# A change to a kernel

A Trainium2 kernel in Tile for eight cores. Each change is traced through the code before it is run; then its result is given, and at the end why.

## The inputs

From the reference program:

~~~python
D_MODEL = 2048
BATCH = 1
SEQ = 256
DEPTH = 1
MIX_WIDTH = D_MODEL
ATTN_HEAD_DIM = 128
ATTN_WIDTH = MIX_WIDTH // 2
ATTN_HEADS = ATTN_WIDTH // ATTN_HEAD_DIM
MOBA_BLOCK = 256
MOBA_TOPK = 3
MOBA_QCHUNK = 32
REL_BUCKETS = 32
REL_MAX_DIST = 128
SSM_WIDTH = MIX_WIDTH - ATTN_WIDTH
SSM_HEAD_DIM = 64
SSM_HEADS = SSM_WIDTH // SSM_HEAD_DIM
SSM_GROUPS = 2
SSM_HEADS_PER_GROUP = SSM_HEADS // SSM_GROUPS
SSM_STATE = 128
SSM_CONV = 4
SSM_CHUNK = 128
SSM_CONV_CH = SSM_WIDTH + 2 * SSM_GROUPS * SSM_STATE
IN_COLS = 3 * ATTN_WIDTH + SSM_WIDTH + SSM_CONV_CH + SSM_HEADS
FFN_HIDDEN = 256 * (-(-8 * D_MODEL // (3 * 256)))
FFN_CONV = 3
NORM_EPS = 1e-6
NEG = -1e30
kernel_name = 'hybrid_moba_ssd_convffn'
_drawn_inputs = setup_float32
def setup_float32(seed: int = 0) -> dict:
    key = jax.random.key(0)
    ks = jax.random.split(key, 18)
    f32 = jnp.float32
    def normal(k, shape, scale):
        return jax.random.normal(k, shape, f32) * scale
    def gain(k, width):
        return 1.0 + normal(k, (DEPTH, width), 0.02)
    x = normal(ks[0], (BATCH, SEQ, D_MODEL), 1.0)
    rel_bias = normal(ks[1], (REL_BUCKETS, ATTN_HEADS), 0.5)
    ln_mix_pre = gain(ks[2], D_MODEL)
    w_in = normal(ks[3], (DEPTH, D_MODEL, IN_COLS), D_MODEL ** -0.5)
    ssm_conv_w = normal(ks[4], (DEPTH, SSM_CONV, SSM_CONV_CH), SSM_CONV ** -0.5)
    ssm_conv_b = normal(ks[5], (DEPTH, SSM_CONV_CH), 0.02)
    dt0 = jnp.exp(jax.random.uniform(ks[6], (DEPTH, SSM_HEADS), f32, math.log(1e-3), math.log(1e-1)))
    dt_bias = dt0 + jnp.log(-jnp.expm1(-dt0))
    a_log = jnp.log(jax.random.uniform(ks[7], (DEPTH, SSM_HEADS), f32, 1.0, 16.0))
    d_skip = 1.0 + normal(ks[8], (DEPTH, SSM_HEADS), 0.1)
    ssm_norm_w = gain(ks[9], SSM_WIDTH)
    w_out = normal(ks[10], (DEPTH, MIX_WIDTH, D_MODEL), MIX_WIDTH ** -0.5)
    ln_mix_post = gain(ks[11], D_MODEL)
    ln_ffn_pre = gain(ks[12], D_MODEL)
    w_ffn_up = normal(ks[13], (DEPTH, D_MODEL, 2 * FFN_HIDDEN), D_MODEL ** -0.5)
    ffn_conv_w = normal(ks[14], (DEPTH, FFN_CONV, 2 * FFN_HIDDEN), FFN_CONV ** -0.5)
    ffn_conv_b = normal(ks[15], (DEPTH, 2 * FFN_HIDDEN), 0.02)
    w_ffn_down = normal(ks[16], (DEPTH, FFN_HIDDEN, D_MODEL), FFN_HIDDEN ** -0.5)
    ln_ffn_post = gain(ks[17], D_MODEL)
    return {'x': x, 'rel_bias': rel_bias, 'ln_mix_pre': ln_mix_pre, 'w_in': w_in,
            'ssm_conv_w': ssm_conv_w, 'ssm_conv_b': ssm_conv_b, 'dt_bias': dt_bias, 'a_log': a_log,
            'd_skip': d_skip, 'ssm_norm_w': ssm_norm_w, 'w_out': w_out, 'ln_mix_post': ln_mix_post,
            'ln_ffn_pre': ln_ffn_pre, 'w_ffn_up': w_ffn_up, 'ffn_conv_w': ffn_conv_w,
            'ffn_conv_b': ffn_conv_b, 'w_ffn_down': w_ffn_down, 'ln_ffn_post': ln_ffn_post}
def setup_float32(seed=0):
    import zlib
    import numpy as np
    out = dict(_drawn_inputs(seed))
    spreads = {}
    factors = {'ssm_norm_w': 3.671,
     'ln_mix_post': 3.532,
     'ln_ffn_pre': 3.511,
     'ffn_conv_b': 3.477,
     'ln_ffn_post': 4.892}
    for name, (base, spread) in spreads.items():
        noise = np.random.default_rng([zlib.crc32(name.encode()), seed]).standard_normal(out[name].shape)
        drawn = base * np.exp(spread * noise) if base else spread * noise
        out[name] = jnp.asarray(drawn.astype(out[name].dtype))
    for name, factor in factors.items():
        out[name] = (out[name] * factor).astype(out[name].dtype)
    return out
def setup_inputs():
    return {k: jnp.asarray(v).astype(jnp.bfloat16) for k, v in setup_float32(0).items()}
~~~

## The kernel

This version passes the check below.

~~~python
import math
import numpy as np
import ml_dtypes
import concourse.bass as bass
from concourse import mybir
from concourse.replica_groups import get_hbm_peer
BF = mybir.dt.bfloat16
F32 = mybir.dt.float32
AF = mybir.ActivationFunctionType
ALU = mybir.AluOpType
AX = mybir.AxisListType
A8 = ("core_a", "core_b", "hbm")
EPS = 1e-6
NEG = -1e30
RT = math.sqrt(2048.0)
RG = math.sqrt(512.0)
ALL = [list(range(8))]
def input_shard_spec():
    return {
        "w_out": (None, None, A8),
        "w_ffn_down": (None, None, A8),
        "ln_mix_post": (None, A8),
        "ln_ffn_post": (None, A8),
        "rel_bias": (None, A8),
        "dt_bias": (None, A8),
        "a_log": (None, A8),
        "d_skip": (None, A8),
        "ssm_norm_w": (None, A8),
    }
def _bucket_onehot():
    e = np.zeros((33, 512), np.float32)
    for i in range(511):
        rel = 255 - i
        if rel < 0:
            e[32, i] = 1.0
            continue
        if rel < 16:
            b = rel
        else:
            v = np.float32(math.log(np.float32(rel) / np.float32(16))) / np.float32(math.log(8.0)) * np.float32(16)
            b = min(16 + int(v), 31)
        e[b, i] = 1.0
    e[32, 511] = 1.0
    return e.astype(ml_dtypes.bfloat16)
def _consts():
    r = np.arange(128)
    ident = np.eye(128, dtype=np.float32)
    mask = np.where(r[None, :] < r[:, None], np.float32(NEG), np.float32(0))
    u = (r[:, None] <= r[None, :]).astype(np.float32)
    lst = (r[:, None] > r[None, :]).astype(np.float32)
    ca = np.concatenate([ident, mask], axis=1).astype(ml_dtypes.bfloat16)
    cb = np.concatenate([u, lst], axis=1).astype(ml_dtypes.bfloat16)
    return ca, cb
def kernel(tc, ins, outs):
    nc = tc.nc
    out = outs[0][0]
    x = ins["x"][0]
    w_in = ins["w_in"][0]
    w_out = ins["w_out"][0]
    w_up = ins["w_ffn_up"][0]
    w_dn = ins["w_ffn_down"][0]
    ca_np, cb_np = _consts()
    ca_d = nc.inline_tensor(ca_np, name="ca")
    cb_d = nc.inline_tensor(cb_np, name="cb")
    e_d = nc.inline_tensor(_bucket_onehot(), name="onehot")
    bias_d = nc.dram_tensor("bias_scr", [128, 512], BF)
    sp = nc.sync
    ET = mybir.EngineType
    pid = sp.snap(sp.partition_id())
    pidg = nc.gpsimd.snap(nc.gpsimd.partition_id())
    V, S, T, G = nc.vector, nc.scalar, nc.tensor, nc.gpsimd
    pidV = V.snap(V.partition_id())
    parV = V.snap(pidV % 2)
    parS = S.snap(S.partition_id() % 2)
    parT = T.snap(T.partition_id() % 2)
    SYNC = mybir.DependencyInfo(mybir.DependencyClass.Sync, mybir.DependencyReason.DATA)
    def mm(o, l, r, start, stop):
        return T.matmul(o, l, r, start=start, stop=stop, skip_group_check=True)
    def exchange(dst, src, t, **kw):
        with tc.collective(replica_groups=ALL, shared_outs=[dst], sems=1, stream=f"h{t}") as cc:
            (rs,) = cc.sems
            inc = cc.remote_dma_broadcast_einops(dst, src, remote_sem=rs, **kw)
            cc.wait_inc(rs, inc, acquire=[dst])
    def pair_exchange(rx, tx, name):
        with tc.collective(replica_groups=ALL, shared_outs=[rx[:]], sems=1, stream=name) as cc:
            for arm in tc.SwitchCoreId([ET.Pool], n=128):
                peer = get_hbm_peer(arm.pa)
                cc.remote_dma(
                    rx[:], tx[:], remote_sem=cc.sems[0], pid=peer.peer_pid, routing_id=peer.peer_routing_id, dma_engine_mask=peer.peer_dma_mask
                )
            cc.wait_inc(cc.sems[0], 16, acquire=[rx[:]])
    def together(*gens):
        gens = list(gens)
        while gens:
            for g in list(gens):
                if next(g, 1):
                    gens.remove(g)
    with tc.sbuf_pool(name="W", bufs=1) as W, tc.psum_pool(name="acc", bufs=5) as PA, tc.psum_pool(
        name="ps", bufs=3
    ) as PS, tc.manual_schedule(engines={ET.PE, ET.Activation, ET.DVE, ET.SP, ET.Pool}):
        keep = [tc.sbuf_pool(name=f"U{n}", bufs=n) for n in (2, 4, 7)]
        R2, R4, R7 = (p.__enter__() for p in keep)
        early = tc.sbuf_pool(name="E", bufs=1)
        E = early.__enter__()
        xt = E.tile([128, 2, 1024], BF, name="xt")
        wi = W.tile([128, 5, 8, 256], BF, name="wi")
        wbc = E.tile([128, 8, 2, 128], BF, name="wbc")
        wdt = E.tile([128, 8, 4], BF, name="wdt")
        xT = E.tile([128, 8, 256], BF, name="xT")
        junk = E.tile([128, 1024], BF, name="junk")
        wo = W.tile([128, 16, 256], BF, name="wo")
        wu = W.tile([128, 16, 2, 704], BF, name="wu")
        xf = W.tile([128, 2, 2048], BF, name="xf")
        ca = W.tile([128, 256], BF, name="ca_s")
        cb = E.tile([128, 256], BF, name="cb_s")
        cf = W.tile([128, 384], F32, name="cf_s")
        ones = W.tile([128, 256], BF, name="ones")
        eoh = E.tile([33, 512], BF, name="eoh")
        idb, maskn = ca[:, 0:128], ca[:, 128:256]
        idf, uf, lstf = cf[:, 0:128], cf[:, 128:256], cf[:, 256:384]
        mhalf = W.tile([128, 8], F32, name="mhalf")
        def rsqrt(dst, src):
            G.tensor_tensor(dst, src, mhalf[:, 0 : src.shape[1]], ALU.pow)
        xv = x.rearrange("(t p) d -> p t d", p=128)
        wv = w_in[bass.ds((pid % 2) * 1024, 1024), :].rearrange("(kb p) c -> p kb c", p=128)
        lnr = E.tile([8, 128], BF, name="lnr")
        nwr = W.tile([1, 128], BF, name="nwr")
        sp.dma_start(out=ca[:], in_=ca_d[:, :])
        for t in range(2):
            sp.dma_start(out=xt[:, t, :], in_=xv[:, t, bass.ds((pid % 2) * 1024, 1024)])
        sp.dma_start(out=lnr[:], in_=ins["ln_mix_pre"][0].rearrange("(kb p) -> kb p", p=128)[bass.ds((pid % 2) * 8, 8), :])
        def wseg(s):
            return sp.dma_start(out=wi[:, s, :, :], in_=wv[:, :, bass.ds((pid // 2) * 256 + 1024 * s, 256)])
        wseg(4)
        for g in range(2):
            sp.dma_start(out=wbc[:, :, g, :], in_=wv[:, :, bass.ds((pid // 4) * 128 + 5120 + 256 * g, 128)])
        sp.dma_start(out=wdt[:], in_=wv[:, :, bass.ds((pid // 2) * 4 + 5632, 4)])
        sp.dma_start(out=eoh[:], in_=e_d[:, :])
        sp.dma_start(out=cb[:], in_=cb_d[:, :])
        sp.dma_start(out=nwr[:], in_=ins["ssm_norm_w"][:, :])
        wseg(0)
        wseg(1)
        def warm(n):
            w = PA.tile([128, 256], F32, tag="acc")
            for i in range(n):
                mm(w[:], ones[:, 0:128], ones[:], i == 0, i == n - 1)
        def held(dma, *deps):
            for d in deps:
                tc.add_manual_dep(dma.ins, d.ins.name, SYNC, reason="hold the load back")
            return dma
        relb = W.tile([33, 1], BF, name="relb")
        V.memset(relb[:], NEG)
        V.memset(ones[:], 1.0)
        V.memset(mhalf[:], -0.5)
        dtb = W.tile([128, 2], BF, name="dtb")
        alg = W.tile([128, 2], BF, name="alg")
        dsk = W.tile([128, 2], BF, name="dsk")
        cw = E.tile([4, 3, 128], BF, name="cw")
        cbr = E.tile([1, 3, 128], BF, name="cbr")
        G.dma_start(out=alg[:], in_=ins["a_log"][0:1, :].to_broadcast([128, 2]))
        G.dma_start(out=dtb[:], in_=ins["dt_bias"][0:1, :].to_broadcast([128, 2]))
        G.dma_start(out=dsk[:], in_=ins["d_skip"][0:1, :].to_broadcast([128, 2]))
        G.dma_start(out=relb[0:32, :], in_=ins["rel_bias"][:, :])
        cwv = ins["ssm_conv_w"][0][:, 1024:1536].rearrange("k (g c) -> k g c", g=2)
        cbv = ins["ssm_conv_b"][:, 1024:1536].rearrange("k (g c) -> k g c", g=2)
        G.dma_start(out=cw[:, 0, :], in_=ins["ssm_conv_w"][0][:, bass.ds(pidg * 128, 128)])
        G.dma_start(out=cw[:, 1:3, :], in_=cwv[:, :, bass.ds((pidg // 4) * 128, 128)])
        G.dma_start(out=cbr[:, 0, :], in_=ins["ssm_conv_b"][:, bass.ds(pidg * 128, 128)])
        G.dma_start(out=cbr[:, 1:3, :], in_=cbv[:, :, bass.ds((pidg // 4) * 128, 128)])
        warm(18)
        early_r = tc.sbuf_pool(name="RE", bufs=3)
        R = early_r.__enter__()
        tx1 = E.tile([128, 396], F32, name="tx1f")
        tx2 = E.tile([128, 2, 128], BF, name="tx2")
        tx3 = E.tile([128, 2, 128], BF, name="tx3")
        tx4 = E.tile([128, 4, 128], BF, name="tx4")
        rx1 = E.tile([128, 396], F32, name="rx1")
        rx2 = E.tile([128, 2, 128], BF, name="rx2")
        rx3 = E.tile([128, 2, 128], BF, name="rx3")
        rx4 = E.tile([128, 4, 128], BF, name="rx4")
        tx1b = tx1[:, 0:384].bitcast(BF).rearrange("p (g f) -> p g f", g=3)
        rx1b = rx1[:, 0:384].bitcast(BF).rearrange("p (g f) -> p g f", g=3)
        raw = E.tile([128, 3, 260], BF, name="raw")
        scr = W.tile([1, 4], F32, name="scr")
        ssq0 = W.tile([128, 2], F32, name="ssq0")
        lnc = W.tile([128, 8], F32, name="lnc")
        V.memset(tx1[:, 384:396], 0.0)
        V.memset(raw[:, :, 0:3], 0.0)
        V.memset(scr[:], 0.0)
        for t in range(2):
            S.activation(junk[:], xt[:, t, :], AF.Square, accum_out=ssq0[:, t : t + 1])
        for kb in range(8):
            tp = PA.tile([128, 256], BF, tag="acc")
            for t in range(2):
                T.transpose(tp[:, 128 * t : 128 * t + 128], xt[:, t, 128 * kb : 128 * kb + 128], idb)
            if kb == 0:
                lnp = PS.tile([128, 8], BF, tag="ps")
                T.transpose(lnp[:], lnr[:], idb[0:8, 0:8])
                V.tensor_scalar(lnc[:], lnp[:], RT, None, ALU.mult)
            if kb in (3, 6):
                S.activation(xT[:, kb, :], tp[:], AF.Copy, scale=lnc[:, kb : kb + 1])
            else:
                V.tensor_scalar(xT[:, kb, :], tp[:], lnc[:, kb : kb + 1], None, ALU.mult)
        V.tensor_scalar(ssq0[:], ssq0[:], 1024 * EPS, None, ALU.add)
        V.tensor_copy(tx1[:, 384:386], ssq0[:])
        V.tensor_copy(xf[:, :, bass.ds(parV * 1024, 1024)], xt[:])
        aneg = W.tile([128, 2], F32, name="aneg")
        S.activation(aneg[:], alg[:], AF.Exp)
        S.activation(scr[:, 0:1], scr[:, 1:2], AF.Softplus)
        def proj(s):
            ps = PA.tile([128, 2, 256], F32, tag="acc")
            for h in range(2):
                for kb in range(8):
                    mm(ps[:, h, :], wi[:, s, kb, 128 * h : 128 * h + 128], xT[:, kb, :], h + kb == 0, kb == 7)
            return ps
        V.tensor_copy(cf[:, 128:384], cb[:])
        V.tensor_copy(cf[:, 0:128], idb)
        xs_ps = proj(4)
        S.activation(tx1b[:, 0:1, :], xs_ps[:, bass.ds(1 - parS, 1), :], AF.Copy)
        bc_ps = PA.tile([128, 2, 256], F32, tag="acc")
        for g in range(2):
            for kb in range(8):
                mm(bc_ps[:, g, :], wbc[:, kb, g, :], xT[:, kb, :], g + kb == 0, kb == 7)
        S.activation(tx1b[:, 1:3, :], bc_ps[:], AF.Copy)
        dt_ps = PS.tile([128, 2, 2, 2], F32, tag="ps")
        for t in range(2):
            for kb in range(8):
                mm(dt_ps[:, t, :, :].rearrange("p a b -> p (a b)"), xT[:, kb, 128 * t : 128 * t + 128], wdt[:, kb, :], kb == 0, kb == 7)
        dt_own = E.tile([128, 2, 2], F32, name="dt_own")
        V.tensor_copy(tx1[:, 386:390].rearrange("p (a o b) -> p a o b", a=2, o=1), dt_ps[:, :, bass.ds(1 - parV, 1), :])
        last1 = V.tensor_copy(dt_own[:].unsqueeze(2), dt_ps[:, :, bass.ds(parV, 1), :])
        pair_exchange(rx1, tx1, "p1")
        held(wseg(3), last1)
        wseg(2)
        cwp = PS.tile([128, 4, 4], BF, tag="ps")
        for g in range(3):
            T.transpose(cwp[:, g, :], cw[0:4, g, :], idb[0:4, 0:4])
        T.transpose(cwp[:, 3, 0:1], nwr[:], idb[0:1, 0:1])
        rlb = E.tile([33, 128], BF, name="rlb")
        V.tensor_copy(rlb[:], relb[:].to_broadcast([33, 128]))
        bp = PS.tile([128, 512], F32, tag="ps")
        mm(bp[:], rlb[:], eoh[:], True, True)
        brow = E.tile([128, 512], BF, name="brow")
        S.activation(brow[:], bp[:], AF.Copy)
        cwc = E.tile([128, 3, 4], F32, name="cwc")
        V.tensor_scalar(cwc[:], cwp[:, 0:3, :], 0.5, None, ALU.mult)
        nwc = W.tile([128, 1], F32, name="nwc")
        V.tensor_scalar(nwc[:], cwp[:, 3, 0:1], RG, None, ALU.mult)
        diag = E.tile([128, 12, 128], BF, name="diag")
        for g in range(3):
            for k in range(4):
                if g == 0:
                    S.activation(diag[:, 4 * g + k, :], idb, AF.Copy, scale=cwc[:, g, k : k + 1])
                else:
                    V.tensor_scalar(diag[:, 4 * g + k, :], idb, cwc[:, g, k : k + 1], None, ALU.mult)
        sp.dma_start(out=bias_d[:, :], in_=brow[:])
        fw = W.tile([4, 2, 704], BF, name="fw")
        for s in range(2):
            sp.dma_start(out=fw[0:3, s, :], in_=ins["ffn_conv_w"][0][:, bass.ds(pid * 704 + 5632 * s, 704)])
            sp.dma_start(out=fw[3:4, s, :], in_=ins["ffn_conv_b"][:, bass.ds(pid * 704 + 5632 * s, 704)])
        lnB = E.tile([128, 2, 256], BF, name="lnB")
        for i, n in enumerate(("ln_mix_post", "ln_ffn_post")):
            sp.dma_start(out=lnB[:, i, :], in_=ins[n][0:1, :].to_broadcast([128, 256]))
        lnr16 = W.tile([16, 128], BF, name="lnr16")
        sp.dma_start(out=lnr16[:], in_=ins["ln_ffn_pre"][0].rearrange("(kb p) -> kb p", p=128))
        bias = E.tile([128, 2, 256], BF, name="bias")
        bt = bias_d[:, :]
        def own(ps, rx):
            mm(ps[:, bass.ds(parT, 1), :].squeeze(1), idb, rx, False, True)
        r0 = W.tile([128, 2], F32, name="r0")
        r0s = W.tile([128, 2], F32, name="r0s")
        ssx = W.tile([128, 2], F32, name="ssx")
        dtr = W.tile([128, 2, 2], F32, name="dtr")
        dt = W.tile([128, 2, 2], F32, name="dt")
        dA = W.tile([128, 2, 2], F32, name="dA")
        qT = E.tile([128, 256], BF, name="qT")
        kT = E.tile([128, 256], BF, name="kT")
        vt = E.tile([128, 2, 128], BF, name="vt")
        zs = E.tile([128, 256], F32, name="zs")
        gz = E.tile([128, 256], F32, name="gz")
        thz = E.tile([128, 256], F32, name="thz")
        xbc = E.tile([128, 3, 256], BF, name="xbc")
        xdt = E.tile([128, 2, 2, 64], BF, name="xdt")
        ccol = W.tile([128, 8], F32, name="ccol")
        cbh = E.tile([1, 3, 128], BF, name="cbh")
        dskf = W.tile([128, 1], F32, name="dskf")
        loads, K4 = [], (0, 4, 8, 12)
        def paced(dma, depth, *deps):
            loads.append(held(dma, *deps, *(loads[-depth : len(loads) - depth + 1] if len(loads) >= depth else [])))
        def load_wo(k, *deps):
            wov = w_out.rearrange("(kb p) c -> p kb c", p=128)
            paced(sp.dma_start(out=wo[:, k : k + 4, :], in_=wov[:, k : k + 4, :]), 3, *deps)
        V.tensor_tensor(ssx[:], ssq0[:], rx1[:, 384:386], ALU.add)
        rsqrt(r0[:], ssx[:])
        V.tensor_tensor(dt_own[:], dt_own[:], rx1[:, 386:390].rearrange("p (a b) -> p a b", a=2), ALU.add)
        qk = [PA.tile([128, 2, 2, 128], F32, tag="acc", name="qk0")]
        zv = []
        def head_proj(ps, i, s, h, t, kbs=range(8)):
            for kb in kbs:
                mm(ps[:, i, h, :], wi[:, s, kb, 128 * h : 128 * h + 128], xT[:, kb, 128 * t : 128 * t + 128], i + h + kb == 0, False)
        def v_proj(ps, t, kbs=range(8)):
            for kb in kbs:
                mm(ps[:, 1].rearrange("p a b -> p (a b)"), xT[:, kb, 128 * t : 128 * t + 128], wi[:, 2, kb, :], False, kb == 7)
        def tx_copy(tx, ps):
            return S.activation(tx.unsqueeze(2), ps[:, :, bass.ds(1 - parS, 1), :], AF.Copy)
        head_proj(qk[0], 0, 0, 0, 0)
        head_proj(qk[0], 0, 0, 1, 0)
        head_proj(qk[0], 1, 1, 0, 0)
        head_proj(qk[0], 1, 1, 1, 0)
        r0p = PS.tile([128, 256], F32, tag="ps")
        for t in range(2):
            mm(r0p[:, 128 * t : 128 * t + 128], r0[:, t : t + 1].to_broadcast([128, 128]), idf, True, True)
        own(xs_ps, rx1b[:, 0, :])
        for g in range(2):
            mm(bc_ps[:, g, :], idb, rx1b[:, 1 + g, :], False, True)
        for t in range(2):
            V.scalar_tensor_tensor(dtr[:, t, :], dt_own[:, t, :], r0[:, t : t + 1], dtb[:], ALU.mult, ALU.add)
        V.tensor_scalar(cbh[:], cbr[:], 0.5, None, ALU.mult)
        V.tensor_scalar(aneg[:], aneg[:], -1.0, None, ALU.mult)
        last2 = tx_copy(tx2[:], qk[0])
        pair_exchange(rx2, tx2, "p2")
        r0row = E.tile([128, 256], F32, name="r0row")
        S.activation(r0row[:], r0p[:], AF.Copy)
        load_wo(0, last2)
        load_wo(4)
        for t in range(2):
            src = bass.AP(bt.tensor, 255 - 128 * t, [[511, 128], [1, 128 * (t + 1)]])
            sp.dma_start(out=bias[:, t, 0 : 128 * (t + 1)], in_=src)
        S.activation(dt[:], dtr[:], AF.Softplus)
        S.activation(scr[:, 2:3], scr[:, 1:2], AF.Tanh)
        for t in range(2):
            c_ = slice(3 + 128 * t, 131 + 128 * t)
            ts_ = slice(128 * t, 128 * t + 128)
            V.tensor_tensor(raw[:, 0:1, c_], xs_ps[:, bass.ds(parV, 1), ts_], r0row[:, ts_].unsqueeze(1), ALU.mult)
            V.tensor_tensor(raw[:, 1:3, c_], bc_ps[:, :, ts_], r0row[:, ts_].unsqueeze(1).to_broadcast([128, 2, 128]), ALU.mult)
            if t == 0:
                V.tensor_tensor(dA[:], dt[:], aneg[:].unsqueeze(1).to_broadcast([128, 2, 2]), ALU.mult)
        V.tensor_scalar(r0s[:], r0[:], 128.0**-0.5, None, ALU.mult)
        for h in range(2):
            V.tensor_copy(dskf[64 * h : 64 * h + 64, :], dsk[64 * h : 64 * h + 64, h : h + 1])
        def conv(t):
            cp = PS.tile([128, 3, 128], F32, tag="ps")
            for g in range(3):
                for k in range(4):
                    mm(cp[:, g, :], diag[:, 4 * g + k, :], raw[:, g, 128 * t + k : 128 * t + k + 128], g + k == 0, False)
                mm(cp[:, g, :], cbh[:, g, :], ones[0:1, 0:128], False, True)
            th = R.tile([128, 3, 128], F32, tag="th")
            S.activation(th[:], cp[:], AF.Tanh)
            yield
            V.scalar_tensor_tensor(xbc[:, :, 128 * t : 128 * t + 128], th[:], 1.0, cp[:], ALU.add, ALU.mult)
        pays, ends, pms = [], [], []
        ub = W.tile([128, 11, 258], BF, name="ub")
        V.memset(ub[:, :, 0:2], 0.0)
        gTs = [W.tile([128, 6, 128], BF, name=f"gT{t}") for t in range(2)]
        for t in range(2):
            V.memset(gTs[t][64:128, 5, :], 0.0)
        tm, xr = (wi[:, i].rearrange("p a b -> p (a b)") for i in (4, 0))
        hTs = [wi[:, i].rearrange("p a (u b) -> p (a u) b", u=2) for i in (1, 3)]
        wut = wi[:, 2].rearrange("p a (u b) -> p (a u) b", u=2)
        gms = [W.tile([128, 8, 262], BF, name=f"gm{t}") for t in range(2)]
        zv.append(PA.tile([128, 2, 2, 128], F32, tag="acc", name="zv0"))
        head_proj(zv[0], 0, 3, 0, 0)
        head_proj(zv[0], 0, 3, 1, 0)
        dA2 = dA[:].rearrange("p a b -> p (a b)")
        cpp = PS.tile([128, 8], F32, tag="ps")
        mm(cpp[:, 0:4], uf, dA2, True, True)
        mm(cpp[:, 4:8], lstf, dA2, True, True)
        V.tensor_scalar(ccol[:, 0:4], cpp[:, 0:4], -1.0, None, ALU.mult)
        V.tensor_copy(ccol[:, 4:8], cpp[:, 4:8])
        c0, c1 = conv(0), conv(1)
        next(c0)
        v_proj(zv[0], 0)
        last3 = tx_copy(tx3[:], zv[0])
        pair_exchange(rx3, tx3, "p3")
        together(c0)
        load_wo(8)
        load_wo(12)
        def second_half():
            qk.append(PA.tile([128, 2, 2, 128], F32, tag="acc", name="qk1"))
            for i in range(2):
                for h in range(2):
                    for half in (range(4), range(4, 8)):
                        head_proj(qk[1], i, i, h, 1, half)
                        yield
            tx_copy(tx4[:, 0:2, :], qk[1])
            zv.append(PA.tile([128, 2, 2, 128], F32, tag="acc", name="zv1"))
            for h in range(2):
                for half in (range(4), range(4, 8)):
                    head_proj(zv[1], 0, 3, h, 1, half)
                    yield
            for half in (range(4), range(4, 8)):
                v_proj(zv[1], 1, half)
                yield
            tx_copy(tx4[:, 2:4, :], zv[1])
            pair_exchange(rx4, tx4, "p4")
        def qk_lands(t, rx):
            ts_ = slice(128 * t, 128 * t + 128)
            for i in (1, 0):
                mm(qk[t][:, i, bass.ds(parT, 1), :].squeeze(1), idb, rx[:, i, :], False, True)
            V.tensor_tensor(kT[:, ts_].unsqueeze(1), qk[t][:, 1, bass.ds(parV, 1), :], r0row[:, ts_].unsqueeze(1), ALU.mult)
            V.tensor_copy(qT[:, ts_].unsqueeze(1), qk[t][:, 0, bass.ds(parV, 1), :])
        def steps(t):
            xp = PS.tile([128, 2, 64], BF, tag="ps")
            T.transpose(xp[:].rearrange("p a b -> p (a b)"), xbc[:, 0, 128 * t : 128 * t + 128], idb)
            V.tensor_tensor(xdt[:, t], xp[:], dt[:, t, :].unsqueeze(2).to_broadcast([128, 2, 64]), ALU.mult)
        def gate(t, rx):
            ts_ = slice(128 * t, 128 * t + 128)
            for i in range(2):
                mm(zv[t][:, i, bass.ds(parT, 1), :].squeeze(1), idb, rx[:, i, :], False, True)
            V.tensor_tensor(zs[:, ts_].unsqueeze(1), zv[t][:, 0, bass.ds(parV, 1), :], r0row[:, ts_].unsqueeze(1), ALU.mult)
            S.activation(thz[:, ts_], zs[:, ts_], AF.Tanh, scale=0.5)
            S.activation(vt[:, t : t + 1, :], zv[t][:, 1, bass.ds(parS, 1), :], AF.Copy, scale=r0[:, t : t + 1])
            yield
            V.scalar_tensor_tensor(gz[:, ts_], thz[:, ts_], 1.0, zs[:, ts_], ALU.add, ALU.mult)
        def attn(t, pay):
            nk = t + 1
            ts_ = slice(128 * t, 128 * t + 128)
            sps = PA.tile([128, 256], F32, tag="acc")
            mm(sps[:, 0 : 128 * nk], qT[:, ts_], kT[:, 0 : 128 * nk], True, True)
            yield
            lg = R.tile([128, 256], F32, tag="lg")
            L = lg[:, 0 : 128 * nk]
            V.scalar_tensor_tensor(L, sps[:, 0 : 128 * nk], r0s[:, t : t + 1], bias[:, t, 0 : 128 * nk], ALU.mult, ALU.add)
            nmx = R.tile([128, 1], F32, tag="nmx")
            V.tensor_reduce(nmx[:], L, AX.X, ALU.max, negate=True)
            pe = R.tile([128, 256], F32, tag="pe")
            sm = R.tile([128, 1], F32, tag="sm")
            S.activation(pe[:, 0 : 128 * nk], L, AF.Exp, bias=nmx[:], accum_out=sm[:])
            yield
            rc = R.tile([128, 1], F32, tag="rc")
            V.reciprocal(rc[:], sm[:])
            pn = R.tile([128, 256], BF, tag="pn")
            V.tensor_scalar(pn[:, 0 : 128 * nk], pe[:, 0 : 128 * nk], rc[:], None, ALU.mult)
            ptp = PS.tile([128, 256], BF, tag="ps")
            for j in range(nk):
                T.transpose(ptp[:, 128 * j : 128 * j + 128], pn[:, 128 * j : 128 * j + 128], idb)
            yield
            pt = R.tile([128, 256], BF, tag="pt")
            V.tensor_copy(pt[:, 0 : 128 * nk], ptp[:, 0 : 128 * nk])
            op = PA.tile([128, 128], F32, tag="acc")
            for j in range(nk):
                mm(op[:], vt[:, j, :], pt[:, 128 * j : 128 * j + 128], j == 0, j == nk - 1)
            yield
            ends.append(S.activation(pay[:, 0:128], op[:], AF.Copy))
        def ssd(t, pay):
            nk = t + 1
            ts_ = slice(128 * t, 128 * t + 128)
            mts = []
            for j in range(nk):
                rp = PS.tile([128, 3, 128], F32, tag="ps")
                for h in range(2):
                    mm(rp[:, h, :], dA[:, t, h : h + 1].to_broadcast([128, 128]), uf, True, j != t)
                    if j == t:
                        mm(rp[:, h, :], idb, maskn, False, True)
                mm(rp[:, 2, :], xbc[:, 1, 128 * j : 128 * j + 128], xbc[:, 2, ts_], True, True)
                ex = R.tile([128, 2, 128], F32, tag="ex")
                for h in range(2):
                    b = ccol[:, 2 * t + h : 2 * t + h + 1] if j == t else ccol[:, 4 + 2 * j + h : 5 + 2 * j + h]
                    S.activation(ex[:, h, :], rp[:, h, :], AF.Exp, bias=b)
                mt = R.tile([128, 2, 128], BF, tag="mt")
                mts.append((rp, ex, mt))
                yield
            yp = PS.tile([128, 128], F32, tag="ps")
            for j, (rp, ex, mt) in enumerate(mts):
                V.tensor_tensor(mt[:], ex[:], rp[:, 2, :].unsqueeze(1).to_broadcast([128, 2, 128]), ALU.mult)
                for h in range(2):
                    mm(yp[64 * h : 64 * h + 64, :], xdt[:, j, h, :], mt[:, h, :], j == 0, j == nk - 1)
            yield
            y1 = R.tile([128, 128], F32, tag="y1")
            V.scalar_tensor_tensor(y1[:], xbc[:, 0, ts_], dskf[:], yp[:], ALU.mult, ALU.add)
            y2 = R.tile([128, 128], F32, tag="y2")
            V.scalar_tensor_tensor(y2[:], y1[:], 0.5, gz[:, ts_], ALU.mult, ALU.mult)
            sq = R.tile([128, 128], BF, tag="sq")
            S.activation(sq[:], y2[:], AF.Square)
            V.tensor_scalar(pay[:, 128:256], y2[:], nwc[:], None, ALU.mult)
            qp = PS.tile([128, 1], F32, tag="ps")
            mm(qp[:], sq[:], ones[:, 0:1], True, True)
            yield
            pays.append(V.tensor_scalar(pay[:, 256:258].bitcast(F32), qp[:], 128 * EPS, None, ALU.add))
        def send_mixed(t, pay):
            gat = W.tile([128, 8, 258], BF, name=f"gat{t}")
            exchange(gat[:].bitcast(F32), pay[:].bitcast(F32), t, repeat="R p f -> S p R f")
            return gat
        uv = w_up.rearrange("(kb p) c -> p kb c", p=128)
        def load_up(s, co, n, k0, k1, *deps):
            return held(sp.dma_start(out=wu[:, k0:k1, s, co : co + n], in_=uv[:, k0:k1, bass.ds(pid * 704 + 5632 * s + co, n)]), *deps)
        ssg = W.tile([128, 2, 2], F32, name="ssg")
        rg = W.tile([128, 2, 2], F32, name="rg")
        def out_proj(t, gat):
            sp_ = PA.tile([128, 2, 256], F32, tag="acc")
            for g in range(2):
                for c in range(4):
                    mm(sp_[:, g, :], gat[:, 4 * g + c, 128:256], wo[:, 8 + 4 * g + c, :], c == 0, c == 3)
            yield
            V.tensor_reduce(ssg[:, t, :], gat[:].rearrange("p (g r) f -> p g r f", g=2)[:, :, :, 256:258].bitcast(F32).squeeze(3), AX.X, ALU.add)
            rsqrt(rg[:, t, :], ssg[:, t, :])
            yield
            ap_ = PA.tile([128, 256], F32, tag="acc")
            for c in range(8):
                mm(ap_[:], gat[:, c, 0:128], wo[:, c, :], c == 0, c == 7)
            yield
            a1 = R.tile([128, 256], F32, tag="a1")
            V.tensor_scalar(a1[:], sp_[:, 0, :], rg[:, t, 0:1], None, ALU.mult)
            a2 = R.tile([128, 256], F32, tag="a2")
            V.scalar_tensor_tensor(a2[:], sp_[:, 1, :], rg[:, t, 1:2], a1[:], ALU.mult, ALU.add)
            mx = R.tile([128, 256], F32, tag="mx")
            V.tensor_tensor(mx[:], ap_[:], a2[:], ALU.add)
            yield
            pm = W.tile([128, 262], BF, name=f"pm{t}")
            sc = pm[:, 256:262].bitcast(F32)
            jk = R.tile([128, 256], BF, tag="jk")
            S.activation(jk[:], mx[:], AF.Square, accum_out=sc[:, 0:1])
            V.tensor_tensor(pm[:, 0:256], mx[:], lnf[:, 0, :], ALU.mult)
            jk2 = R.tile([128, 256], BF, tag="jk2")
            S.activation(jk2[:], pm[:, 0:256], AF.Square, accum_out=sc[:, 1:2])
            jk3 = R.tile([128, 256], BF, tag="jk3")
            V.scalar_tensor_tensor(jk3[:], pm[:, 0:256], 2.0, xo[:, t, :], ALU.mult, ALU.mult, accum_out=sc[:, 2:3])
            pms.append(V.tensor_scalar(sc[:, 0:1], sc[:, 0:1], 256 * EPS, None, ALU.add))
            exchange(gms[t][:].bitcast(F32), pm[:].bitcast(F32), t, repeat="R p f -> S p R f")
            yield
        r1s = {}
        r2rows = [W.tile([128, 128], F32, name=f"r2row{t}") for t in range(2)]
        dgs = [W.tile([128, 128], BF, name=f"dg{t}") for t in range(2)]
        def mid_norm(t, gm):
            red = W.tile([128, 3], F32, name=f"red{t}")
            V.tensor_reduce(red[:], gm[:, :, 256:262].bitcast(F32).rearrange("p r f -> p f r"), AX.X, ALU.add)
            r1 = W.tile([128, 1], F32, name=f"r1_{t}")
            r2 = W.tile([128, 1], F32, name=f"r2_{t}")
            rsqrt(r1[:], red[:, 0:1])
            r1s[t] = r1
            hT = hTs[t]
            hps = []
            for c in range(4):
                hp = (PS if c % 2 else PA).tile([128, 4, 128], F32, tag="ps" if c % 2 else "acc", name=f"hp{t}{c}")
                hps.append(hp)
                for k in range(4):
                    mm(hp[:, k, :], xf[:, t, 512 * c + 128 * k : 512 * c + 128 * k + 128], idb, k == 0, False)
            yield
            V.tensor_scalar(dgs[t][:], idb, r1[:], None, ALU.mult)
            v = W.tile([128, 2], F32, name=f"v{t}")
            V.scalar_tensor_tensor(v[:, 0:1], red[:, 1:2], r1[:], red[:, 2:3], ALU.mult, ALU.add)
            V.scalar_tensor_tensor(v[:, 1:2], v[:, 0:1], r1[:], ssx[:, t : t + 1], ALU.mult, ALU.add)
            V.tensor_scalar(v[:, 1:2], v[:, 1:2], 2048 * EPS, None, ALU.max)
            rsqrt(r2[:], v[:, 1:2])
            for c, hp in enumerate(hps):
                for k in range(4):
                    mm(hp[:, k, :], gm[:, 2 * c + k // 2, 128 * (k % 2) : 128 * (k % 2) + 128], dgs[t][:], False, True)
                if c % 2:
                    k4 = slice(4 * c, 4 * c + 4)
                    V.tensor_tensor(hT[:, k4, :], hp[:], lnpre[:, k4].unsqueeze(2).to_broadcast([128, 4, 128]), ALU.mult)
                else:
                    for k in range(4):
                        kb = 4 * c + k
                        S.activation(hT[:, kb, :], hp[:, k, :], AF.Copy, scale=lnpre[:, kb : kb + 1])
            yield
            r2p = PS.tile([128, 128], F32, tag="ps")
            mm(r2p[:], r2[:].to_broadcast([128, 128]), idf, True, True)
            S.activation(r2rows[t][:], r2p[:], AF.Copy)
        gs = {}
        def up(t, hT, order):
            gT = gTs[t]
            cv = {}
            def finish(m):
                c2 = cv[m]
                if m < 5:
                    ge = R7.tile([128, 128], BF, tag="ge")
                    S.activation(ge[:], c2[:], AF.Gelu_apprx_tanh)
                    cv[m] = ge
                elif m < 10:
                    V.tensor_tensor(gT[:, m - 5, :], cv[m - 5][:], c2[:], ALU.mult)
                    if m == 7:
                        ga = L_.tile([128, 8, 384], BF, name=f"ga{t}")
                        gs[t] = [ga]
                        exchange(ga[:], gT[:, 0:3, :].rearrange("p m k -> p (m k)"), t, repeat="R p f -> S p R f")
                else:
                    ge = R7.tile([128, 128], BF, tag="ge")
                    S.activation(ge[0:64, :], c2[0][0:64, :], AF.Gelu_apprx_tanh)
                    V.tensor_tensor(gT[0:64, 5, :], ge[0:64, :], c2[1][:], ALU.mult)
            def taps(m, c0):
                c1 = R2.tile([128, 128], F32, tag="c1")
                V.scalar_tensor_tensor(c1[:], ub[:, m, 1 + 128 * t : 129 + 128 * t], fwc[:, m, 1:2], c0[:], ALU.mult, ALU.add)
                c2 = R4.tile([128, 128], F32, tag="c2")
                if m < 10:
                    V.scalar_tensor_tensor(c2[:], ub[:, m, 128 * t : 128 + 128 * t], fwc[:, m, 0:1], c1[:], ALU.mult, ALU.add)
                    cv[m] = c2
                else:
                    c3 = R2.tile([64, 128], F32, tag="c3")
                    for s, o in ((0, c2[0:64, :]), (1, c3[:])):
                        pr = slice(64 * s, 64 * s + 64)
                        V.scalar_tensor_tensor(o, ub[pr, m, 128 * t : 128 + 128 * t], fwc[pr, m, 0:1], c1[pr, :], ALU.mult, ALU.add)
                    cv[m] = (c2, c3)
            prev, done = None, None
            for m in order:
                up_ = PA.tile([128, 128], F32, tag="acc")
                for kb in range(16):
                    if m < 10:
                        w = wu[:, kb, m // 5, 128 * (m % 5) : 128 * (m % 5) + 128]
                    else:
                        w = wut[:, kb, :]
                    mm(up_[:], w, hT[:, kb, :], kb == 0, kb == 15)
                yield
                V.tensor_tensor(ub[:, m, 2 + 128 * t : 130 + 128 * t], up_[:], r2rows[t][:], ALU.mult)
                c0 = R2.tile([128, 128], F32, tag="c0")
                S.activation(c0[:], ub[:, m, 2 + 128 * t : 130 + 128 * t], AF.Identity, scale=fwc[:, m, 2:3], bias=fwc[:, m, 3:4])
                if prev is not None:
                    taps(*prev)
                if done is not None:
                    finish(done)
                done = prev[0] if prev else None
                prev = (m, c0)
            taps(*prev)
            finish(done)
            finish(prev[0])
            gb = L_.tile([128, 8, 384], BF, name=f"gb{t}")
            exchange(gb[:], gT[:, 3:6, :].rearrange("p m k -> p (m k)"), t, repeat="R p f -> S p R f")
            gs[t].append(gb)
        pay0 = W.tile([128, 258], BF, name="pay0")
        pay1 = W.tile([128, 258], BF, name="pay1")
        def feed(s, co, n, ks, depth, *deps):
            for k in ks:
                paced(load_up(s, co, n, k, k + 4), depth, *deps)
        for t in range(2):
            o = (1 - pid % 2) * 1024
            paced(sp.dma_start(out=xf[:, t, bass.ds(o, 1024)], in_=xv[:, t, bass.ds(o, 1024)]), 3)
        feed(0, 0, 256, K4, 3)
        feed(1, 0, 256, K4[:2], 2)
        a0, s0, a1, s1 = attn(0, pay0), ssd(0, pay0), attn(1, pay1), ssd(1, pay1)
        h1 = second_half()
        qk_lands(0, rx2)
        next(s0)
        next(a0)
        next(a0)
        steps(0)
        next(h1)
        next(h1)
        next(h1)
        next(s0)
        next(h1)
        z0 = gate(0, rx3)
        next(z0)
        next(h1)
        next(h1)
        next(a0)
        next(h1)
        together(z0)
        next(a0)
        next(h1)
        next(s0)
        next(h1)
        next(h1)
        together(a0, s0)
        g0 = send_mixed(0, pay0)
        feed(0, 256, 448, K4[:3], 2, pays[0], ends[0])
        next(h1)
        next(h1)
        next(h1)
        lnf = W.tile([128, 2, 256], F32, name="lnf")
        V.tensor_scalar(lnf[:], lnB[:], RT, None, ALU.mult)
        xo = W.tile([128, 2, 256], BF, name="xo")
        V.tensor_copy(xo[:], xf[:, :, bass.ds(pidV * 256, 256)])
        o0 = out_proj(0, g0)
        next(o0)
        next(o0)
        next(o0)
        next(h1)
        next(o0)
        together(h1)
        together(o0)
        next(c1)
        together(c1)
        feed(0, 256, 448, K4[3:], 2, pms[0])
        feed(1, 0, 256, K4[2:], 3)
        feed(1, 256, 448, K4, 2)
        fwp = PS.tile([128, 11, 4], BF, tag="ps")
        for m in range(5):
            for s in range(2):
                T.transpose(fwp[:, 5 * s + m, :], fw[:, s, 128 * m : 128 * m + 128], idb[0:4, 0:4])
        for s in range(2):
            T.transpose(fwp[64 * s : 64 * s + 64, 10, :], fw[:, s, 640:704], idb[0:4, 0:4])
        fwc = W.tile([128, 11, 4], F32, name="fwc")
        V.tensor_copy(fwc[:], fwp[:])
        lpp = PS.tile([128, 16], BF, tag="ps")
        T.transpose(lpp[:], lnr16[:], idb[0:16, 0:16])
        lnpre = W.tile([128, 16], F32, name="lnpre")
        V.tensor_scalar(lnpre[:], lpp[:], RT, None, ALU.mult)
        steps(1)
        next(s1)
        next(s1)
        qk_lands(1, rx4)
        next(a1)
        n0, u0 = mid_norm(0, gms[0]), up(0, hTs[0], [0, 1, 2, 3, 4, 5, 6, 7, 8, 9, 10])
        next(n0)
        next(a1)
        next(s1)
        next(n0)
        next(u0)
        together(n0)
        z1 = gate(1, rx4[:, 2:4, :])
        next(z1)
        next(a1)
        S.activation(scr[:, 3:4], scr[:, 1:2], AF.Gelu_apprx_tanh)
        next(u0)
        together(z1)
        next(a1)
        next(s1)
        next(u0)
        together(a1, s1)
        g1 = send_mixed(1, pay1)
        early_r.__exit__(None, None, None)
        early.__exit__(None, None, None)
        late = tc.sbuf_pool(name="L", bufs=1, reuse_waits="tile")
        L_ = late.__enter__()
        wd = L_.tile([128, 8, 6, 256], BF, name="wd")
        late_r1 = tc.sbuf_pool(name="L1", bufs=1, reuse_waits="tile")
        R1 = late_r1.__enter__()
        late_r = tc.sbuf_pool(name="LR", bufs=2, reuse_waits="tile")
        R = late_r.__enter__()
        def residual(t, r1, gm):
            x1 = R1.tile([128, 2048], F32, name=f"x1_{t}")
            for c in range(4):
                cs = slice(512 * c, 512 * c + 512)
                V.scalar_tensor_tensor(
                    x1[:, cs].rearrange("p (r f) -> p r f", r=2), gm[:, 2 * c : 2 * c + 2, 0:256], r1[:],
                    xf[:, t, cs].rearrange("p (r f) -> p r f", r=2), ALU.mult, ALU.add,
                )
            return x1
        def down(t, g):
            ga, gb = g
            dp = PA.tile([128, 256], F32, tag="acc")
            n = 0
            for m in range(6):
                K = 128 if m < 5 else 64
                src = ga if m < 3 else gb
                for c in range(8):
                    mm(dp[:], src[0:K, c, 128 * (m % 3) : 128 * (m % 3) + 128], wd[0:K, c, m, :], n == 0, n == 47)
                    n += 1
            pf = W.tile([128, 258], BF, name=f"pf{t}")
            jk = R.tile([128, 256], BF, tag="jk")
            S.activation(jk[:], dp[:], AF.Square, accum_out=pf[:, 256:258].bitcast(F32))
            V.tensor_tensor(pf[:, 0:256], dp[:], lnf[:, 1, :], ALU.mult)
            V.tensor_scalar(pf[:, 256:258].bitcast(F32), pf[:, 256:258].bitcast(F32), 256 * EPS, None, ALU.add)
            gf = L_.tile([128, 8, 258], BF, name=f"gf{t}")
            exchange(gf[:].bitcast(F32), pf[:].bitcast(F32), t, repeat="R p f -> S p R f")
            return gf
        def final(t, gf, x1):
            red = R.tile([128, 1], F32, tag="redf")
            V.tensor_reduce(red[:], gf[:, :, 256:258].bitcast(F32).squeeze(2), AX.X, ALU.add)
            r3 = R.tile([128, 1], F32, tag="r3")
            rsqrt(r3[:], red[:])
            oc = (tm, xr)[t]
            def piece(c):
                cs = slice(512 * c, 512 * c + 512)
                two = lambda ap: ap.rearrange("p (r f) -> p r f", r=2)
                if c < 3:
                    V.scalar_tensor_tensor(two(oc[:, cs]), gf[:, 2 * c : 2 * c + 2, 0:256], r3[:], two(x1[:, cs]), ALU.mult, ALU.add)
                else:
                    fo = hTs[t].rearrange("p a b -> p (a b)")[:, 0:1024].bitcast(F32)
                    S.activation(two(fo), gf[:, 2 * c : 2 * c + 2, 0:256], AF.Copy, scale=r3[:])
                    G.tensor_tensor(oc[:, cs], fo, x1[:, cs], ALU.add)
                sp.dma_start(out=out[128 * t : 128 * t + 128, cs], in_=oc[:, cs])
            piece(0)
            piece(1)
            yield
            piece(2)
            piece(3)
        o1, n1 = out_proj(1, g1), mid_norm(1, gms[1])
        next(u0)
        next(u0)
        next(o1)
        next(o1)
        next(o1)
        next(o1)
        next(u0)
        together(o1)
        wdv = w_dn.rearrange("(c r) d -> r c d", c=8)
        for m in range(6):
            K = 128 if m < 5 else 64
            paced(sp.dma_start(out=wd[0:K, :, m, :], in_=wdv[128 * m : 128 * m + K, :, :]), 2, pms[1])
        for _ in range(3):
            next(u0)
        next(n1)
        for s in range(2):
            V.tensor_copy(wut[:, :, 64 * s : 64 * s + 64], wu[:, :, s, 640:704])
        next(u0)
        next(u0)
        next(n1)
        together(u0)
        together(n1)
        together(up(1, hTs[1], [0, 5, 1, 6, 2, 7, 3, 8, 4, 9, 10]))
        x10 = residual(0, r1s[0], gms[0])
        f0 = down(0, gs[0])
        x11 = residual(1, r1s[1], gms[1])
        n0 = final(0, f0, x10)
        next(n0)
        f1 = down(1, gs[1])
        together(n0)
        together(final(1, f1, x11))
        late_r.__exit__(None, None, None)
        late_r1.__exit__(None, None, None)
        late.__exit__(None, None, None)
        for p in reversed(keep):
            p.__exit__(None, None, None)
~~~

## The check

Each version is built for the chip and then run in the instruction-level simulator with its race detector on. The run must end, and the outputs must be finite and agree with the reference within bounds. A version can fail by a data race, a semaphore race, a deadlock, NaN or inf, wrong values, a read of memory that it has not written, or a refusal by the build. The simulator fills memory that was never written with NaN and refuses most reads of bytes that still belong to an earlier tile. Tile gives a tile its slot at its first write; tiles of one tag take their slots in the order in which the code first writes them, while other ready work may be reordered; a deadlock over slots is found when the kernel is built.

## Change 1, to the kernel above

~~~diff
--- before.py
+++ after.py
@@ -344,6 +344,7 @@
                 for k in range(4):
                     mm(cp[:, g, :], diag[:, 4 * g + k, :], raw[:, g, 128 * t + k : 128 * t + k + 128], g + k == 0, False)
                 mm(cp[:, g, :], cbh[:, g, :], ones[0:1, 0:128], False, True)
+            yield
             th = R.tile([128, 3, 128], F32, tag="th")
             S.activation(th[:], cp[:], AF.Tanh)
             yield
@@ -368,6 +369,7 @@
         V.tensor_scalar(ccol[:, 0:4], cpp[:, 0:4], -1.0, None, ALU.mult)
         V.tensor_copy(ccol[:, 4:8], cpp[:, 4:8])
         c0, c1 = conv(0), conv(1)
+        next(c0)
         next(c0)
         v_proj(zv[0], 0)
         last3 = tx_copy(tx3[:], zv[0])
@@ -522,12 +524,6 @@
         r2rows = [W.tile([128, 128], F32, name=f"r2row{t}") for t in range(2)]
         dgs = [W.tile([128, 128], BF, name=f"dg{t}") for t in range(2)]
         def mid_norm(t, gm):
-            red = W.tile([128, 3], F32, name=f"red{t}")
-            V.tensor_reduce(red[:], gm[:, :, 256:262].bitcast(F32).rearrange("p r f -> p f r"), AX.X, ALU.add)
-            r1 = W.tile([128, 1], F32, name=f"r1_{t}")
-            r2 = W.tile([128, 1], F32, name=f"r2_{t}")
-            rsqrt(r1[:], red[:, 0:1])
-            r1s[t] = r1
             hT = hTs[t]
             hps = []
             for c in range(4):
@@ -535,6 +531,13 @@
                 hps.append(hp)
                 for k in range(4):
                     mm(hp[:, k, :], xf[:, t, 512 * c + 128 * k : 512 * c + 128 * k + 128], idb, k == 0, False)
+            yield
+            red = W.tile([128, 3], F32, name=f"red{t}")
+            V.tensor_reduce(red[:], gm[:, :, 256:262].bitcast(F32).rearrange("p r f -> p f r"), AX.X, ALU.add)
+            r1 = W.tile([128, 1], F32, name=f"r1_{t}")
+            r2 = W.tile([128, 1], F32, name=f"r2_{t}")
+            rsqrt(r1[:], red[:, 0:1])
+            r1s[t] = r1
             yield
             V.tensor_scalar(dgs[t][:], idb, r1[:], None, ALU.mult)
             v = W.tile([128, 2], F32, name=f"v{t}")
@@ -623,7 +626,7 @@
             o = (1 - pid % 2) * 1024
             paced(sp.dma_start(out=xf[:, t, bass.ds(o, 1024)], in_=xv[:, t, bass.ds(o, 1024)]), 3)
         feed(0, 0, 256, K4, 3)
-        feed(1, 0, 256, K4[:2], 2)
+        feed(1, 0, 256, K4, 3)
         a0, s0, a1, s1 = attn(0, pay0), ssd(0, pay0), attn(1, pay1), ssd(1, pay1)
         h1 = second_half()
         qk_lands(0, rx2)
@@ -650,10 +653,7 @@
         next(h1)
         together(a0, s0)
         g0 = send_mixed(0, pay0)
-        feed(0, 256, 448, K4[:3], 2, pays[0], ends[0])
-        next(h1)
-        next(h1)
-        next(h1)
+        together(h1)
         lnf = W.tile([128, 2, 256], F32, name="lnf")
         V.tensor_scalar(lnf[:], lnB[:], RT, None, ALU.mult)
         xo = W.tile([128, 2, 256], BF, name="xo")
@@ -662,15 +662,12 @@
         next(o0)
         next(o0)
         next(o0)
-        next(h1)
-        next(o0)
-        together(h1)
+        next(c1)
         together(o0)
-        next(c1)
+        feed(0, 256, 448, K4, 2, pms[0])
+        feed(1, 256, 448, K4, 2)
+        qk_lands(1, rx4)
         together(c1)
-        feed(0, 256, 448, K4[3:], 2, pms[0])
-        feed(1, 0, 256, K4[2:], 3)
-        feed(1, 256, 448, K4, 2)
         fwp = PS.tile([128, 11, 4], BF, tag="ps")
         for m in range(5):
             for s in range(2):
@@ -683,29 +680,29 @@
         T.transpose(lpp[:], lnr16[:], idb[0:16, 0:16])
         lnpre = W.tile([128, 16], F32, name="lnpre")
         V.tensor_scalar(lnpre[:], lpp[:], RT, None, ALU.mult)
+        next(a1)
         steps(1)
         next(s1)
         next(s1)
-        qk_lands(1, rx4)
         next(a1)
-        n0, u0 = mid_norm(0, gms[0]), up(0, hTs[0], [0, 1, 2, 3, 4, 5, 6, 7, 8, 9, 10])
+        next(s1)
+        n0, u0 = mid_norm(0, gms[0]), up(0, hTs[0], [0, 1, 5, 6, 2, 7, 3, 8, 4, 9, 10])
+        z1 = gate(1, rx4[:, 2:4, :])
+        next(z1)
+        next(n0)
+        S.activation(scr[:, 3:4], scr[:, 1:2], AF.Gelu_apprx_tanh)
+        next(a1)
+        together(z1)
         next(n0)
         next(a1)
         next(s1)
         next(n0)
+        together(a1, s1)
+        g1 = send_mixed(1, pay1)
         next(u0)
         together(n0)
-        z1 = gate(1, rx4[:, 2:4, :])
-        next(z1)
-        next(a1)
-        S.activation(scr[:, 3:4], scr[:, 1:2], AF.Gelu_apprx_tanh)
         next(u0)
-        together(z1)
-        next(a1)
-        next(s1)
         next(u0)
-        together(a1, s1)
-        g1 = send_mixed(1, pay1)
         early_r.__exit__(None, None, None)
         early.__exit__(None, None, None)
         late = tc.sbuf_pool(name="L", bufs=1, reuse_waits="tile")
@@ -779,6 +776,7 @@
         for _ in range(3):
             next(u0)
         next(n1)
+        next(n1)
         for s in range(2):
             V.tensor_copy(wut[:, :, 64 * s : 64 * s + 64], wu[:, :, s, 640:704])
         next(u0)
~~~

### Trace

**1. The diff, hunk by hunk.**
- `conv`: a `yield` between the `cp` matmuls (tag "ps") and the `th`/Tanh.
- An extra `next(c0)`.
- `mid_norm`: the four `hp` tiles (two "acc", two "ps") move ahead of `red`, `r1`, `rsqrt`, with a new `yield` between them.
- `feed(1, 0, 256, K4, 3)` now issues all four loads early; a `feed` with deps `pays[0], ends[0]` goes.
- `together(h1)` replaces three `next(h1)`; the later `next(h1)` and `together(h1)` go.
- `next(c1)` moves ahead of `together(o0)`; the feeds into columns 256:704 of `wu` follow; `qk_lands(1, rx4)` comes before `together(c1)`.
- The `a1`/`s1`/`n0`/`z1`/`u0` interleaving is rewritten; the order of `up(0)` changes.
- One more `next(n1)`.

**2. conv(0) and conv(1).** Does splitting the generator lose a stage? Stage 1 is the matmuls, stage 2 `th`, stage 3 the `scalar_tensor_tensor`. For c0: two `next` calls, then `together(c0)` runs stage 3. For c1: `next(c1)` is stage 1, and `together(c1)` runs stages 2 and 3. `xbc[:, :, 128:256]` is therefore written before `steps(1)` and s1 read it. The `cp` of c1 holds one "ps" bank across `together(o0)` and `qk_lands`, and neither takes a "ps" tile. Nothing is missing.

**3. second_half and p4.** `h1` has 8 + 4 + 2 = 14 yields. Ten `next` calls (3, 1, 2, 1, 1, 2) precede `together(h1)`, which finishes it, including `pair_exchange(rx4, tx4, "p4")`. `qk_lands(1, rx4)` comes later, so `rx4` is acquired before its read. The exchange order per core is g0, p4, then the pm0 exchange, as before. "acc" tiles live then: qk1, zv1, `sp_`, `ap_`, which is four of five.

**4. The loads.** Is every part of `wu` still filled? s=0 and s=1, columns 0:256, K4 in full: the two early feeds. s=0 and s=1, columns 256:704, K4 in full: after `together(o0)`. `load_up` covers kb in fours, so 0..15 is complete. `pms[0]` is appended inside `out_proj`, and `together(o0)` precedes the feed that names it. That dependency needs gat0, `wo` and `xf`, all issued earlier on SP. No cycle arises there.

**5. up(0) order.** [0,1,5,6,2,7,...]: each m in 5..9 comes after m-5, so `cv[m - 5]` is a `ge` when used. `m == 7` sends gT[:, 0:3], and 5, 6 and 7 have all been finished by then. `finish(7)` runs while index 7 is handled, the eighth `next(u0)`, after `L_` exists (three calls precede it). m = 10 needs `wut`; nine calls precede its copy, so it is in time.

**6. The "ps" tag in the rewritten tail.** `PS` has `bufs=3`; with five for `PA` that is 8 tiles, each padded to a bank, and the Trainium skill gives 8 banks per partition, so there is no spare. Run by hand after `lpp` has been read:
- `next(a1)` #1: `sps`, tag "acc".
- `steps(1)`: `xp`, read at once by V.
- `next(s1)` #1 and #2: `rp` for j=0 and `rp` for j=1. Two "ps" tiles live.
- `next(a1)` #2: `lg`, `nmx`, `pe`.
- `next(s1)` #3: `yp`, the third. The `V.tensor_tensor(mt[:], ex[:], rp[:, 2, :]...)` lines read both `rp`, which frees them. `yp` stays until `V.scalar_tensor_tensor(y1[:], xbc[:, 0, ts_], dskf[:], yp[:], ...)`, which belongs to `next(s1)` #4.
- `next(z1)`: `zv1` consumed.
- `next(n0)` #1: hp0 and hp2 on "acc", hp1 and hp3 on "ps". Live on "ps": yp, hp1, hp3, so the tag is full. Each `hp` still has its `mm(hp[:, k, :], gm..., dgs[t][:], False, True)` to come, in `next(n0)` #3.
- `next(a1)` #3: `ptp = PS.tile([128, 256], BF, tag="ps")` with two transposes. This is a fourth tile.

**7. Can ptp get a slot?** Having more tiles than slots is not in itself fatal: the earlier code wrote hp3 while V had still to read both rp0 and rp1. There V reached the `mt` lines with no wait on PE work behind hp3, so PE merely stalled. The same test is needed here.

What frees yp? V executes `y1`. The text on V after `ptp` is: `gz` from `together(z1)`, `red` from `next(n0)` #2, then from `next(a1)` #4 `V.tensor_copy(pt[:, 0 : 128 * nk], ptp[:, 0 : 128 * nk])`, and only then `y1` from `next(s1)` #4. The copy of `pt` reads `ptp`. The Trainium skill calls the VectorE queue strict FIFO, so `y1` cannot overtake a waiting `pt` copy.

What frees hp1 or hp3? Their final matmuls are on PE in `next(n0)` #3, behind the `ptp` transposes on that same engine, and those matmuls start and complete in program order; V reads hp1 and hp3 after that.

So the ring is: the PE transpose into `ptp` waits for a slot; yp's slot waits for V `y1`; V `y1` stands behind the V `pt` copy; the `pt` copy waits for the PE transpose into `ptp`. The hp alternatives close on PE alone.

**8. Could another order break the ring?** If the scheduler could place `y1` before the `pt` copy, yp would be freed, since `y1` needs only yp, `xbc` and `dskf`. But the kernel runs under `tc.manual_schedule(engines={ET.PE, ET.Activation, ET.DVE, ET.SP, ET.Pool})`, which names DVE and PE. Its implementation is not printed, but its name and the hand interleaving of generators point to text order on each engine. Whichever of the three slots is chosen, the ring stays closed.

**9. The remaining places.** `mid_norm` now has three yields. For n0, three `next` calls and `together(n0)` complete it. For n1 there are `next` ×2, `next`, and `together(n1)`. By `mid_norm(1)` no "ps" tile of a1 or s1 is open, so its two "ps" tiles fit. `r1s[t]` is set in stage 2, before `residual` reads it. `red` waits for gms[0], sent by every core in `together(o0)`, so no second ring appears.

**10. Weighing.** Loads, exchanges, conv stages and the `up` order close. The fault is the fourth "ps" tile: `ptp` is demanded while yp, hp1 and hp3 are open, and every release lies behind `ptp` itself. It does not depend on timing. The forecast is a slot deadlock found when the kernel is built, with freedom to reorder V as the only way out.

Verdict before the run: it deadlocks (chance of passing: 8 in 100).

### Result

The version deadlocked.

~~~text
concourse.bass_interp.DeadlockException: Deadlock detected!
Tile ptp_1327 (needed by I-1328, InstMatmult from kernel.py::438) is waiting for a slot of tag 'ps' of pool 'ps' (bufs=3); all of that tag's slots are held by hp01_1307, hp03_1317, yp_1290.
If the tiles on a line above must be live at the same time, raise bufs= for their tag or give some of them another tag.
Core 0, ins I-1329, InstMatmult from kernel.py::438 deadlocked waiting for instruction I-1328, InstMatmult from kernel.py::438 to start in instruction I-1329
Core 0, ins I-1337, InstTensorCopy from kernel.py::441 deadlocked waiting for instruction I-1328, InstMatmult from kernel.py::438 to complete in instruction I-1337
Core 0, ins I-1337, InstTensorCopy from kernel.py::441 deadlocked waiting for instruction I-1329, InstMatmult from kernel.py::438 to complete in instruction I-1337
Core 0, ins I-1339, InstMatmult from kernel.py::78 deadlocked waiting for instruction I-1337, InstTensorCopy from kernel.py::441 to complete in instruction I-1339
Core 0, ins I-1339, InstMatmult from kernel.py::78 deadlocked waiting for instruction I-1329, InstMatmult from kernel.py::438 to start in instruction I-1339
Core 0, ins I-1340, InstMatmult from kernel.py::78 deadlocked waiting for instruction I-1337, InstTensorCopy from kernel.py::441 to complete in instruction I-1340
Core 0, ins I-1340, InstMatmult from kernel.py::78 deadlocked waiting for instruction I-1339, InstMatmult from kernel.py::78 to start in instruction I-1340
Core 0, ins I-1342, InstTensorScalarPtr from kernel.py::472 deadlocked waiting for instruction I-1337, InstTensorCopy from kernel.py::441 to start in instruction I-1342
Core 0, ins I-1344, InstTensorScalarPtr from kernel.py::474 deadlocked waiting for instruction I-1342, InstTensorScalarPtr from kernel.py::472 to complete in instruction I-1344
Core 0, ins I-1346, InstActivation from kernel.py::476 deadlocked waiting for i
~~~

## Trying a fix

Steps 6 and 7 found this fault: `ptp_1327` is refused while `yp_1290`, `hp01_1307` and `hp03_1317` fill tag 'ps'; I-1337, the `pt` copy, waits for transposes I-1328 and I-1329. A repair must write `ptp` before the `hp` tiles; `red` still follows them.

~~~diff
--- before.py
+++ after.py
@@ -690,7 +690,7 @@
         z1 = gate(1, rx4[:, 2:4, :])
         next(z1)
-        next(n0)
         S.activation(scr[:, 3:4], scr[:, 1:2], AF.Gelu_apprx_tanh)
         next(a1)
+        next(n0)
         together(z1)
         next(n0)
~~~

Now `yp` and `ptp` hold two slots, hp01 takes the third, and hp03 waits for the `pt` copy, whose transposes precede it on PE. On V only `gz` and `red` come between, and neither needs hp03. `qp` then takes the slot that `y1` frees. Four tiles still share three slots, so PE stalls at hp03 until `red` has its exchange. The remaining risk is a fault later in the tail that the build never reached. Chance of passing: 84 in 100.

The patched version passed the check.

The run confirms that writing `ptp` first breaks the ring; it was not made on a chip. The patch cures the fault and keeps the change. It gives up part of an overlap: `hp03` now waits for the `pt` copy, behind `red` and its exchange. "A repair must write `ptp` before the `hp` tiles" is too strong, since the message also offers another tag.

## Why change 1 failed

The deciding rule is that, when all of its tag's slots are held, a tile's first write waits until one of them is released, while under `tc.manual_schedule` each engine it names keeps the written order. In the kernel before the change the same `hp` line was safe, because `together(n0)` stood before the `next(a1)` that writes `ptp`: both `hp` tiles of that tag were already finished.

On a chip. The build stops while the instructions are being ordered, so no program exists and nothing reaches a chip.

The trace in hindsight. The forecast was right, and by the reported cause. Steps 6 and 7 decided it.

Step 5 is false in "the eighth `next(u0)`". The code after the yield of index 7 runs in the ninth call. Three calls still precede `L_`, so the conclusion stands.

Step 4 is false in "all issued earlier on SP". `wo` and one half of `xf` are loaded by `sp.dma_start` (V copies the other half from `xt`), but `gat0` is filled by `exchange`, a remote broadcast from the cores, and no `sp.dma_start` writes it. `g0 = send_mixed(0, pay0)` is still written ahead of that feed, so the conclusion of no cycle there stands.

Step 8 rested on the unprinted implementation of `tc.manual_schedule`. The line that has I-1342 waiting for I-1337 to start settles that doubt: DVE kept the written order.

The patched version passed, so the check found no second fault behind the first.

To carry over. When generator steps are reordered under a manual schedule, list the live tiles of each tag at each new allocation. Where the tag is full, check that some holder can be released without the new tile: none of its remaining accesses may wait for work on that tile, whether through data or through the order of an engine.
